# A change to a kernel

A Trainium2 kernel in raw Bass. Each change is traced through the code before it is run; then its result is given, and at the end why.

## The inputs

From the reference program:

~~~python
D_MODEL = 1024
BATCH = 1
SEQ = 512
DEPTH = 2
HEAD_DIM = 64
N_TOK_HEADS = 12
TOK_W = N_TOK_HEADS * HEAD_DIM
N_MEM_HEADS = 4
MEM_W = N_MEM_HEADS * HEAD_DIM
MIX_W = TOK_W + MEM_W
N_MEM = 256
Q_BLOCK = 128
DECAY_LORA = 64
AAA_LORA = 64
GATE_LORA = 128
RWKV_SHIFT_W = 3 * TOK_W + DECAY_LORA + AAA_LORA + GATE_LORA
RWKV_IN_W = RWKV_SHIFT_W + MEM_W
FOX_IN_W = 4 * TOK_W + N_TOK_HEADS + MEM_W
N_EXPERTS = 64
TOP_K = 6
D_EXPERT = 256
D_SHARED = 256
ROUTED_SCALE = 2.5
EXPERT_BLOCK = 128
N_FOX_LAYERS = (DEPTH + 1) // 2
N_RWKV_LAYERS = DEPTH // 2
DEEPNORM_ALPHA = (2 * DEPTH) ** 0.25
DEEPNORM_BETA = (8 * DEPTH) ** -0.25
LN_EPS = 1e-5
GN_EPS = 64e-5
kernel_name = 'hybrid_fox_rwkv7_memxattn_moe_deepnorm'
~~~

The reference program's inputs, by name, type and shape:

~~~text
x: float32 [1, 512, 1024]
mem: float32 [1, 256, 1024]
mem_ln_g: float32 [1024]
mem_ln_b: float32 [1024]
w_mem_kv: float32 [1024, 512]
fox_w_in: float32 [1, 1024, 3340]
fox_b_f: float32 [1, 12]
rwkv_w_in: float32 [1, 1024, 2816]
rwkv_mu: float32 [1, 2560]
rwkv_w0: float32 [1, 768]
rwkv_w2: float32 [1, 64, 768]
rwkv_a0: float32 [1, 768]
rwkv_a2: float32 [1, 64, 768]
rwkv_g2: float32 [1, 128, 768]
rwkv_k_k: float32 [1, 768]
rwkv_k_a: float32 [1, 768]
rwkv_r_k: float32 [1, 12, 64]
rwkv_lnx_g: float32 [1, 768]
rwkv_lnx_b: float32 [1, 768]
w_out: float32 [2, 1024, 1024]
ln1_g: float32 [2, 1024]
ln1_b: float32 [2, 1024]
w_router: float32 [2, 1024, 64]
router_bias: float32 [2, 64]
w_exp_gate: float32 [2, 64, 1024, 256]
w_exp_up: float32 [2, 64, 1024, 256]
w_exp_down: float32 [2, 64, 256, 1024]
w_sh_gate: float32 [2, 1024, 256]
w_sh_up: float32 [2, 1024, 256]
w_sh_down: float32 [2, 256, 1024]
ln2_g: float32 [2, 1024]
ln2_b: float32 [2, 1024]
~~~

## The kernel

This version passes the check below. Parts that the changes do not touch are left out, as marked.

~~~python
from contextlib import ExitStack
import numpy as np
import concourse.bass as bass
from concourse import mybir
F32, BF16, I32, U32 = mybir.dt.float32, mybir.dt.bfloat16, mybir.dt.int32, mybir.dt.uint32
ALU, ACT, AX = mybir.AluOpType, mybir.ActivationFunctionType, mybir.AxisListType
P = 128
D = 1024
T = 512
NT = T // P
KD = D // P
DEPTH = 2
HD = 64
NH = 12
# ... lines 15 to 19 left out
TOPK = 6
FE = 256
# ... lines 22 to 26 left out
PASS_STEPS = 2
BY_VECTOR = 2
BY_TENSOR = TOPK - BY_VECTOR
# ... lines 30 to 33 left out
ALPHA = (2 * DEPTH) ** 0.25
# ... lines 35 to 40 left out
class Chain:
    def __init__(self, eng, sem, start=0):
        self.eng, self.sem, self.n = eng, sem, start
    def inc(self, ins):
        ins.then_inc(self.sem, 1)
        self.n = self.n + 1
        return ins
    def __call__(self, ins):
        self.inc(ins)
        self.eng.wait_ge(self.sem, self.n)
class Phase(ExitStack):
    def __init__(self, nc):
        super().__init__()
        self.nc, self.sems = nc, []
    def sem(self, name):
        self.sems.append(self.nc.alloc_semaphore(name=name))
        return self.sems[-1]
# ... lines 58 to 65 left out
def constants(K, scope):
    nc = K.nc
    def sb(name, shape, dt=F32):
        return scope.enter_context(nc.sbuf_tensor(name, shape, dt))
    K.ident = sb("ident", [P, P])
    K.before = sb("before", [P, P], BF16)
    K.ident16 = sb("ident16", [P, P], BF16)
    K.causal = sb("causal", [P, P], BF16)
    K.upto = sb("upto_f32", [P, P])
    K.ones = sb("ones_f32", [P, P])
    K.heads = sb("heads", [P, P])
    K.masks4 = sb("masks4", [P, 4 * P], BF16)
    K.level = sb("level", [P, 7, P], BF16)
    K.blocks = sb("blocks", [P, P // BW, BW], BF16)
    K.ones16 = sb("ones16", [P, P], BF16)
    K.iota_e = sb("iota_e", [P, E])
    K.iota_s = sb("iota_s", [P, T])
    K.iota_j = sb("iota_j", [P, TOPK])
    K.levels = sb("levels", [P, EXTRA])
    K.rev_e = sb("rev_e", [P, E])
    K.rev_col = sb("rev_col", [P, 1])
    K.rank_at = sb("rank_at", [P, E])
    K.is_sorted = sb("is_sorted", [P, 1])
    K.fixed_rank = sb("fixed_rank", [P, 1])
    K.e_col16 = sb("e_col16", [P, 1], BF16)
    K.slot_cols = sb("slot_cols", [P, NT, PAIRS, 4], BF16)
    K.rank = sb("rank", [P, NT, E])
    K.gates = sb("gates", [P, NT, TOPK])
    K.plan_pair = sb("plan_pair", [1, MAX_PASSES + 4], I32)
    K.plan_level = sb("plan_level", [1, MAX_PASSES + 4], I32)
    K.plan_slot = sb("plan_slot", [1, MAX_PASSES + 4], I32)
    K.plan_end = sb("plan_end", [1, PAIRS], I32)
    K.plan_turns = sb("plan_turns", [1, 1], I32)
    K.plan_expert = sb("plan_expert", [1, E], I32)
    scratch = sb("iota_scratch", [P, T], I32)
    K.constants_made = scope.enter_context(nc.semaphore("constants_made"))
    def make(pool):
        step = Chain(pool, K.constants_made)
# ... lines 104 to 112 left out
        step.inc(pool.affine_select(out=K.ident[:], in_=K.ident[:], compare_op=ALU.not_equal, fill=1.0, base=0,
                                    pattern=[[-1, P]], channel_multiplier=1))
        K.ident_made = step.n
        step.inc(pool.affine_select(out=K.ident16[:], in_=K.ident16[:], compare_op=ALU.not_equal, fill=1.0, base=0,
                                    pattern=[[-1, P]], channel_multiplier=1))
        step.inc(pool.affine_select(out=K.causal[:], in_=K.causal[:], compare_op=ALU.is_ge, fill=-1e30, base=0,
                                    pattern=[[-1, P]], channel_multiplier=1))
        step.inc(pool.affine_select(out=K.upto[:], in_=K.upto[:], compare_op=ALU.is_ge, fill=0.0, base=0,
                                    pattern=[[1, P]], channel_multiplier=-1))
        step.inc(pool.affine_select(out=K.before[:], in_=K.before[:], compare_op=ALU.is_ge, fill=0.0, base=-1,
                                    pattern=[[1, P]], channel_multiplier=-1))
        for dst, pattern, base, mult in (
                (K.iota_s[:], [[1, T]], 0, 0), (K.iota_e[:], [[1, E]], 0, 0), (K.iota_j[:], [[1, TOPK]], 1, 0),
                (K.levels[:], [[SLOTS, EXTRA]], SLOTS, 0), (K.rev_e[:], [[-1, E]], E - 1, 0), (K.rev_col[:], [[0, 1]], E - 1, -1),
                (K.e_col16[:], [[0, 1]], 0, 1), (K.is_sorted[:], [[0, 1]], 0, 1), (K.rank_at[:, 0:FIXED], [[1, FIXED]], 2 * E, 0),
                (K.rank_at[:, FIXED:E], [[2, ROUNDS], [2 * ROUNDS, SORTED_PAIRS // ROUNDS], [1, 2]], 0, 0)):
# ... lines 129 to 155 left out
        K.all_made = step.n
    return make
class FirstPass:
    def __init__(self, K, L, scope):
        def sb(name, shape, dt):
            return scope.enter_context(K.nc.sbuf_tensor(f"first_{name}{L}", shape, dt, side="right"))
        def sem(name):
            return scope.enter_context(K.nc.semaphore(f"first_{name}{L}"))
        self.K = K
        self.x = sb("x", [P, D], F32)
        self.onehot = sb("onehot", [P, NT, 2, SLOTS], BF16)
        self.tok_f, self.tok, self.ahead = sb("tok_f", [P, 1], F32), sb("tok", [P, 1], I32), sb("ahead", [P, 3], I32)
        self.cleared, self.onehot_made, self.slots_made, self.tok_made, self.index_made, self.gathered = (
            sem(n) for n in ("cleared", "onehot_made", "slots_made", "tok_made", "index_made", "gathered"))
        self.slots = K.banks[6][:, 0:4]
    def one_hot(self, dve):
        K = self.K
# ... lines 173 to 182 left out
    def index_rows(self, dve):
        dve.wait_ge(self.slots_made, 1)
        dve.tensor_scalar(self.tok_f[:], self.slots[:, 0:1], float(NOBODY), self.slots[:, 1:2], ALU.add, ALU.add).then_inc(self.tok_made, 1)
        dve.wait_ge(self.tok_made, 1)
        dve.tensor_copy(self.tok[:], self.tok_f[:])
        for a in range(2):
            half = slice(64 * a, 64 * a + 64)
            last = dve.tensor_tensor(self.ahead[half, 0:1], self.slots[half, 2 + a:3 + a], self.tok_f[half, :], ALU.add)
        last.then_inc(self.index_made, 1)
    def gather(self, pool, L):
        K = self.K
# ... lines 194 to 196 left out
        pool.wait_ge(self.index_made, 1)
# ... lines 198 to 200 left out
class SharedExpert:
    def __init__(self, K, L):
        self.room, self.gate_room = ExitStack(), ExitStack()
        scope = self.room
        self.hidden = scope.enter_context(K.nc.sbuf_tensor(f"sh_h{L}", [P, 2, T], F32, side="right"))
        self.w = scope.enter_context(K.nc.sbuf_tensor(f"w_shd{L}", [P, 2, D], F32, side="right"))
        self.src = K.in_["w_sh_down"][L].rearrange("(j p) d -> p j d", p=P)
        self.first = FirstPass(K, L, self.room)
        self.gate = self.gate_room.enter_context(K.nc.sbuf_tensor(f"w_shg{L}", [P, KD * FE], F32, side="right"))
        self.gate_src = K.in_["w_sh_gate"][L].rearrange("(p k) f -> p (k f)", k=KD)
        self.loaded = scope.enter_context(K.nc.semaphore(f"w_shd{L}_loaded"))
        self.gate_loaded = scope.enter_context(K.nc.semaphore(f"w_shg{L}_loaded"))
    def load(self, eng):
        eng.dma_start(self.gate[:], self.gate_src).then_inc(self.gate_loaded, 16)
        eng.dma_start(self.w[:], self.src).then_inc(self.loaded, 16)
def routed_experts_tables(K, L, shared):
    nc, X, XT, ident = K.nc, K.X, K.XT, K.ident
    B = K.banks
    with Phase(nc) as scope:
        def sb(name, shape, dt=F32):
            return scope.enter_context(nc.sbuf_tensor(f"{name}{L}", shape, dt))
        def sem(name):
            return scope.sem(f"route{L}_{name}")
# ... lines 224 to 253 left out
        loaded, up_loaded = sem("loaded"), sem("up_loaded")
# ... lines 255 to 262 left out
        steps = sem("steps")
        with nc.Block() as block:
            @block.sync
            def _(sp):
                sp.dma_start(bias[:, 0, :], K.in_["router_bias"][L:L + 1, :].broadcast_to([P, E])).then_inc(loaded, 16)
# ... lines 268 to 277 left out
            def _(pe):
                def shared_products(gu, j):
# ... lines 280 to 282 left out
                    else:
                        pe.wait_ge(shared.gate_loaded, 16)
# ... lines 285 to 325 left out
            def _(dve):
                step = Chain(dve, steps)
                dve.wait_ge(loaded, 16)
# ... lines 329 to 336 left out
                dve.wait_ge(steps, step.n)
# ... lines 338 to 343 left out
                dve.wait_ge(steps, step.n)
                for t in range(NT):
                    step.inc(dve.tensor_tensor(hotw4[:, t], hot4[:, t], K.iota_j[:].unsqueeze(2).to_broadcast([P, TOPK, E]), ALU.mult))
                dve.wait_ge(steps, step.n)
# ... lines 348 to 361 left out
                step(dve.tensor_reduce(gsum[:, :, 0], K.gates[:], AX.X, ALU.add))
# ... lines 363 to 376 left out
                with nc.allow_low_precision(reason="multiples of 512 up to 2560 are exact in bfloat16"):
                    step.inc(dve.tensor_scalar(K.slot_cols[:, :, :, 2:4], at.rearrange("p t (i a) -> p t i a", a=2), float(T), -float(T), ALU.mult, ALU.add))
                dve.wait_ge(steps, step.n)
# ... lines 380 to 383 left out
                for t in range(NT):
                    step.inc(dve.scalar_tensor_tensor(K.rank[:, t, 0:E], B[5][:, t * E:(t + 1) * E], 1.0, mask[:, t, :], ALU.add, ALU.mult))
                dve.wait_ge(steps, step.n)
                step(dve.tensor_scalar_add(K.rank[:, :, 0:E], K.rank[:, :, 0:E], -1.0))
                shared.first.one_hot(dve)
                cnt = B[5][:, NT * E:(NT + 1) * E].rearrange("p (i a) -> p i a", a=2)
                step(dve.tensor_reduce(most[:, :, 0], cnt, AX.X, ALU.max))
                step(dve.tensor_tensor(over[:], most[:].to_broadcast([P, PAIRS, EXTRA]), K.levels[:].unsqueeze(1).to_broadcast([P, PAIRS, EXTRA]), ALU.is_gt))
                step(dve.tensor_reduce(n_extra[:], over[:], AX.X, ALU.add))
                step(dve.tensor_scalar_add(n_extra[:], n_extra[:], 1.0))
                step(dve.tensor_tensor_scan(end[:], n_extra[:], n_extra[:], 0.0, ALU.add, ALU.bypass))
                step(dve.tensor_scalar(turn[:], K.iota_s[:, 0:MAX_PASSES].rearrange("p (k u) -> p k u", u=2)[:, :, 0],
                                       end[:, PAIRS - 1:PAIRS], None, ALU.is_lt))
                step(dve.tensor_reduce(gsum[:, 0, :], turn[:], AX.X, ALU.add))
                step.inc(dve.tensor_copy(K.plan_turns[:], gsum[0:1, 0, :]))
                step(dve.scalar_tensor_tensor(gsum[:, 1, :], gsum[:, 0, :], 2.0, end[:, PAIRS - 1:PAIRS], ALU.mult, ALU.subtract))
                step(dve.tensor_scalar(end[:, 1:PAIRS], end[:, 1:PAIRS], gsum[:, 1, :], None, ALU.add))
# ... lines 401 to 403 left out
                step(dve.tensor_reduce(plan[:, 0:1], ended[:], AX.X, ALU.add))
                step(dve.tensor_reduce(evens[:], ended[:, 0:PAIRS - 1:2], AX.X, ALU.add))
                step(dve.scalar_tensor_tensor(plan[:, 1:2], evens[:], 2.0, plan[:, 0:1], ALU.mult, ALU.subtract))
                step(dve.tensor_tensor(ended[:], ended[:], end[:, 0:PAIRS - 1], ALU.mult))
                step(dve.tensor_reduce(plan[:, 2:3], ended[:], AX.X, ALU.max))
                step(dve.tensor_tensor(plan[:, 2:3], number, plan[:, 2:3], ALU.subtract))
                dve.tensor_scalar_min(plan[:, 2:3], plan[:, 2:3], float(EXTRA)).then_inc(planned, 1)
                shared.first.index_rows(dve)
# ... lines 412 to 416 left out
def load_expert(K, sp, L, e, slot, a, m):
# ... lines 418 to 420 left out
    sp.dma_start(K.W[:, slot, a, m, :], src).then_inc((K.w_gate, K.w_up, K.w_dn)[m][slot], 16)
def expert_loop(K, L, shared, out=None, next_weights=None):
    nc, B, ident = K.nc, K.banks, K.ident
    with Phase(nc) as scope:
        def sb(name, shape, dt=F32):
            return scope.enter_context(nc.sbuf_tensor(f"{name}{L}", shape, dt))
        def sem(name):
            return scope.sem(f"experts{L}_{name}")
        xt_room = K.XT[:].rearrange("p k t -> p (k t)")
        first = shared.first
        onehot = [first.onehot, sb("onehot1", [P, NT, 2, SLOTS], BF16)]
        tok_f = [first.tok_f, sb("tok_f1", [P, 1])]
        tok = [first.tok, sb("tok1", [P, 1], I32)]
        ahead = [sb("ahead0", [P, 3], I32), first.ahead]
        row = [sb(f"row{s}", [P, 1], I32) for s in range(2)]
        xg = [first.x[:], xt_room[:, D:2 * D]]
        xt = [xt_room[:, (2 + s) * D:(3 + s) * D].rearrange("p (k t) -> p k t", k=KD) for s in range(2)]
# ... lines 438 to 445 stand in the diff
        gathered = [first.gathered, sem("gathered1")]
        x_turned, xt_a, xt_d = sem("x_turned"), sem("xt_a"), sem("xt_d")
# ... lines 448 to 453 stand in the diff
            return eng.value_load(table[0:1, bass.ds(n, 1)] if not isinstance(n, int) else table[0:1, n:n + 1],
                                  min_val=0, max_val=most)
        def through(n, s):
            return 8 * (n - s) + 16
        def held(eng, value):
            return value if isinstance(value, int) else eng.to_reg(value)
# ... lines 460 to 473 left out
        def slot_rows(pe, s, n):
            pair = entry(pe, K.plan_pair, n, PAIRS - 1)
            wait_from(pe, index_made, n)
            pe.wait_ge(onehot_made, n + 1)
            for t in range(NT):
                last = pe.matmul(slots, onehot[s][:, t].rearrange("p a s -> p (a s)"),
# ... lines 480 to 482 left out
        def index_rows(dve, s, dst, n, step):
            dve.wait_ge(slots_made, n + 1)
            wait_from(dve, gathered[s], through(n - 2, s))
            step(dve.tensor_scalar(tok_f[s][:], slots[:, 0:1], float(NOBODY), slots[:, 1:2], ALU.add, ALU.add))
            dve.tensor_copy(tok[s][:], tok_f[s][:])
            for a in range(2):
                half = slice(64 * a, 64 * a + 64)
                last = dve.tensor_tensor(dst[half, :], slots[half, 2 + a:3 + a], tok_f[s][half, :], ALU.add)
            last.then_inc(index_made, 1)
        def gather(pool, s, n):
            value = held(pool, n + 1)
            pool.wait_ge(cleared, 1)
            pool.wait_ge(index_made, value)
# ... lines 496 to 498 left out
        def turn_x(pe, s, n):
            pe.wait_ge(gathered[s], through(n, s))
            xk = xg[s].rearrange("p (q k) -> p k q", k=KD)
            for k in range(KD):
                ins = pe.transpose(B[k // 4][:, (k % 4) * P:(k % 4 + 1) * P], xk[:, k, :], ident[:])
                if k % 4 == 3:
                    ins.then_inc(x_turned, 1)
        def keep_xt(eng, s, n, half):
            eng.wait_ge(x_turned, 2 * n + 1 + half)
            dst = xt_room[:, (2 + s) * D + half * 512:(2 + s) * D + half * 512 + 512]
            if half == 0:
                eng.activation(dst, B[0][:], ACT.Copy).then_inc(xt_a, 1)
            else:
                eng.tensor_copy(dst, B[1][:]).then_inc(xt_d, 1)
        def gate_up(pe, s, n, pair, w):
            pe.wait_ge(xt_a, n + 1)
# ... lines 515 to 520 stand in the diff
                        last = pe.matmul((gate, up)[m][64 * a:64 * a + 64, :], xt[s][:, k, 64 * a:64 * a + 64],
                                         K.W[:, w, a, m, k * FE:(k + 1) * FE], start=(k == 0), stop=(k == KD - 1))
                last.then_inc(done, 1)
        def sigmoid(act, n):
            wait_from(act, hidden_done, n)
            act.wait_ge(gate_done, n + 1)
            act.activation(sig[:], gate, ACT.Sigmoid).then_inc(sigmoid_done, 1)
        def hidden(dve, n, step):
            dve.wait_ge(sigmoid_done, n + 1)
            step(dve.tensor_tensor(gu[:], sig[:], gate, ALU.mult))
            dve.wait_ge(gate_up_done, n + 1)
            dve.tensor_tensor(h[:], gu[:], up, ALU.mult).then_inc(hidden_done, 1)
        def turn_h(pe, n):
            pe.wait_ge(hidden_done, n + 1)
            hk = h[:].rearrange("p (q j) -> p j q", j=2)
            for j in range(2):
                last = pe.transpose(B[3][:, j * P:(j + 1) * P], hk[:, j, :], ident[:])
            last.then_inc(h_turned, 1)
# ... lines 539 to 541 left out
        def down(pe, n, pair, w):
# ... lines 543 to 546 left out
            for half in range(2):
                for j in range(2):
                    for a in range(2):
                        at = j * D + half * 512
                        last = pe.matmul(B[5 + half][64 * a:64 * a + 64, :], ht[:, j, 64 * a:64 * a + 64],
                                         K.W[:, w, a, 2, at:at + 512], start=(j == 0), stop=(j == 1))
                last.then_inc(down_done, 1)
        def keep_y(eng, s, n, half):
            wait_from(eng, stored[s], through(n - 2, s))
            eng.wait_ge(down_done, 2 * n + 1 + half)
            dst = y[s][:, half * 512:half * 512 + 512]
            if half == 0:
                eng.activation(dst, B[5][:], ACT.Copy).then_inc(y_a, 1)
            else:
                eng.tensor_copy(dst, B[6][:]).then_inc(y_d, 1)
        def scatter(pool, s, n):
            value = held(pool, n + 1)
            pool.wait_ge(cleared, 1)
            pool.wait_ge(y_a, value)
            pool.wait_ge(y_d, value)
# ... lines 567 to 572 stand in the diff
                def refill(i, slot):
                    passes = sp.value_load(K.plan_end[0:1, bass.ds(i, 1)], min_val=1, max_val=MAX_PASSES)
                    experts = [sp.value_load(K.plan_expert[0:1, bass.ds(2 * i + 4 + a, 1)], min_val=0, max_val=E - 1) for a in range(2)]
                    used, used2 = held(sp, passes), held(sp, passes * 2)
                    sp.wait_ge(gate_done, 1)
                    sp.wait_ge(gate_done, used)
                    for a in range(2):
# ... lines 580 to 588 left out
                ending.load_early(sp)
# ... lines 590 to 592 left out
                ending.load(sp)
            @block.gpsimd
            def _(pool):
# ... lines 596 to 610 left out
                    pool.wait_ge(gathered[s], all_gathered)
                pool.memset(tok_f[0][:], 0.0).then_inc(ending.y_stored, 1)
            @block.tensor
            def _(pe):
                turn_x(pe, 0, 0)
                slot_rows(pe, 1, 1)
                def one_pass(n, u):
# ... lines 618 to 629 stand in the diff
                        from_slot(0)
                loop(pe, one_pass)
                ending.products(pe)
            @block.scalar
            def _(act):
                keep_xt(act, 0, 0, 0)
                def one_pass(n, u):
# ... lines 637 to 639 left out
                loop(act, one_pass)
                ending.scale(act)
            @block.vector
            def _(dve):
                step = Chain(dve, steps)
                one_hot(dve, 1, 1)
                keep_xt(dve, 0, 0, 1)
# ... lines 647 to 659 stand in the diff
                    dve.tensor_copy(ahead[u][:, 0:2], ahead[1 - u][:, 1:3])
# ... lines 661 to 683 stand in the diff
        self.ln.load(sp)
        if self.next_weights is not None:
            self.next_weights.begin(sp)
    def load(self, sp):
        K, ln = self.K, self.ln
        sp.wait_ge(self.y_stored, 1)
        for t in range(NT):
            sp.dma_start(self.rows[:, t, BY_VECTOR:TOPK], self.y[t][:, BY_VECTOR:TOPK]).then_inc(self.loaded_t[t], 16)
            sp.dma_start(self.rows[:, t, 0:BY_VECTOR], self.y[t][:, 0:BY_VECTOR]).then_inc(self.loaded_v[t], 16)
        if self.out is not None:
            for t in range(NT):
                sp.wait_ge(ln.done, 2 * (t + 1))
# ... lines 696 to 722 stand in the diff
        if self.tiles is not None:
            self.tiles.turn(pe, self.ln, NT - 1)
    def sums(self, dve):
# ... lines 726 to 735 stand in the diff
            for half in range(2):
                dve.wait_ge(self.summed, 2 * t + half + 1)
                x = X[:, t, half * 512:(half + 1) * 512]
                step.inc(dve.tensor_tensor(x, x, B[2 * t + half][:], ALU.add))
            dve.wait_ge(self.added, step.n)
            self.ln.normalize(dve, X[:, t, :], t)
        if self.tiles is not None:
            self.tiles.copy_last(dve)
    def scale(self, act):
        K = self.K
        for t in range(NT):
            for j in range(BY_TENSOR):
                act.activation(self.diagonal[:, t, j, :], K.ident[:], ACT.Copy,
                               scale=K.gates[:, t, BY_VECTOR + j:BY_VECTOR + j + 1]).then_inc(self.diagonals, 1)
# ... lines 750 to 755 left out
class LayerNorm:
    def __init__(self, K, scope, name, g, b, room=None):
        nc = K.nc
        self.src = (g, b)
        if room is not None:
            self.g, self.b = room[:, 0:D], room[:, D:2 * D]
        else:
            self.g = scope.enter_context(nc.sbuf_tensor(f"{name}_g", [P, D], F32))
            self.b = scope.enter_context(nc.sbuf_tensor(f"{name}_b", [P, D], F32))
        self.stats = scope.enter_context(nc.sbuf_tensor(f"{name}_stats", [P, 2, 6], F32))
        four = scope.enter_context(nc.sbuf_tensor(f"{name}_mv", [P, 4], F32))
        self.mv, self.eps, self.rstd = four[:, 0:2], four[:, 2:3], four[:, 3:4]
        self.loaded = scope.sem(f"{name}_loaded")
        self.steps = scope.sem(f"{name}_steps")
        self.normal = scope.sem(f"{name}_normal")
        self.rooted = scope.sem(f"{name}_rooted")
        self.done = scope.sem(f"{name}_done")
    def load(self, eng):
        for dst, src in zip((self.g, self.b), self.src):
            eng.dma_start(dst[:], src.broadcast_to([P, D])).then_inc(self.loaded, 16)
    def normalize(self, dve, x, t):
        step = Chain(dve, self.steps, t * 3)
# ... lines 778 to 782 left out
        if t == 0:
            dve.wait_ge(self.loaded, 32)
# ... lines 785 to 789 left out
        dve.scalar_tensor_tensor(x, x, self.rstd, self.b[:], ALU.mult, ALU.add).then_inc(self.done, 2)
    def root(self, act, t):
        act.wait_ge(self.steps, 3 * t + 2)
        act.activation(self.rstd, self.mv[:, 1:2], ACT.Sqrt, bias=self.eps).then_inc(self.rooted, 1)
class TileTurner:
    def __init__(self, K, scope, name, banks):
        self.K, self.banks = K, banks
        self.turned = scope.sem(f"{name}_turned")
        self.by_act = scope.sem(f"{name}_by_act")
        self.by_dve = scope.sem(f"{name}_by_dve")
    def turn(self, pe, ln, t):
# ... lines 801 to 803 left out
        for half in range(2):
            bank = self.banks[2 * t + half]
            for q in range(4):
                last = pe.transpose(bank[:, q * P:(q + 1) * P], self.K.Xk[:, t, 4 * half + q, :], self.K.ident[:])
            last.then_inc(self.turned, 1)
    def parts(self, t, half):
        dst = self.K.XT[:, 4 * half:4 * half + 4, t * P:(t + 1) * P]
        return dst, self.banks[2 * t + half][:].rearrange("p (q t) -> p q t", q=4)
    def copy(self, act, t):
        for half in range(2 if t < NT - 1 else 1):
            act.wait_ge(self.turned, 2 * t + half + 1)
            act.activation(*self.parts(t, half), ACT.Copy).then_inc(self.by_act, 1)
# ... lines 816 to 822 left out
class Turner:
    def __init__(self, K, scope, name, src, dst, n_tiles, n_blocks=KD, n_banks=4):
        self.n_banks = n_banks
        self.K, self.dst, self.n_tiles, self.n_blocks, self.src = K, dst, n_tiles, n_blocks, src
        self.turned = scope.sem(f"{name}_turned")
        self.by_act = scope.sem(f"{name}_by_act")
        self.by_dve = scope.sem(f"{name}_by_dve")
# ... lines 830 to 843 left out
    def copy_even(self, act):
        for k in range(0, self.n_blocks, 2):
            act.wait_ge(self.turned, k + 1)
            act.activation(self.dst[:, k, :], self.K.banks[k % self.n_banks][:, 0:self.n_tiles * P], ACT.Copy).then_inc(self.by_act, 1)
    def copy_odd(self, dve):
        for k in range(1, self.n_blocks, 2):
            dve.wait_ge(self.turned, k + 1)
            dve.tensor_copy(self.dst[:, k, :], self.K.banks[k % self.n_banks][:, 0:self.n_tiles * P]).then_inc(self.by_dve, 1)
# ... lines 852 to 857 left out
def fox_layer(K, L, j, make_constants):
    nc, B, arena = K.nc, K.banks, K.arena
# ... lines 860 to 877 left out
    with Phase(nc) as scope:
        def sb(name, shape, dt=F32):
            return scope.enter_context(nc.sbuf_tensor(name, shape, dt))
        def sem(name):
            return scope.sem(f"foxin_{name}")
        NB = 4
# ... lines 884 to 893 left out
        loaded = [sem(f"loaded{s}") for s in range(NB)]
# ... lines 895 to 904 left out
        with nc.Block() as block:
            @block.sync
            def _(sp):
                for t in range(NT):
                    sp.dma_start(K.X[:, t, :], K.in_["x"][0, t * P:(t + 1) * P, :]).then_inc(x_loaded[t], 16)
                sp.dma_start(wf[:], w_in[:, :, 4 * TOKW:4 * TOKW + NH]).then_inc(loaded_f, 16)
                sp.dma_start(bf[:], K.in_["fox_b_f"][j].rearrange("(h a) -> h a", a=1)).then_inc(loaded_f, 16)
                for n, (kind, c) in enumerate(chunks):
# ... lines 913 to 922 left out
                    sp.dma_start(wc[n % NB][:], w_in[:, :, c0:c0 + WC]).then_inc(loaded[n % NB], 16)
# ... lines 924 to 933 left out
            def _(pe):
# ... lines 935 to 941 left out
                for n, (kind, c) in enumerate(chunks):
# ... lines 943 to 945 left out
                    else:
                        pe.wait_ge(loaded[n % NB], 16 * (n // NB + 1))
# ... lines 948 to 1038 left out
    with ExitStack() as scope:
        w_out = OutWeights(K, scope, L)
        attention(K, L, pairs, dict(qT=qT, kT=kT, v=v, sgT=sgT, qmT=qmT, probT=probT), w_out)
        shared = SharedExpert(K, L)
        output_projection(K, L, w_out, shared)
    return shared
class BlockSolver:
    def __init__(self, K, sems, name, heads):
        self.K, self.heads, self.name = K, heads, name
        self.rows = (heads.stop - heads.start) * NT * BLOCKS
        self.stored, self.loaded, self.steps, self.solved = (
            sems.sem(f"solver_{x}{name}") for x in ("stored", "loaded", "steps", "solved"))
    def take_room(self, scope):
        def sb(n, size):
            return scope.enter_context(self.K.nc.sbuf_tensor(f"solver_{n}{self.name}", [self.rows, size], F32, side="right"))
        n, self.w_flat, self.term = sb("n", BW * BW), sb("w", BW * BW), sb("t", BW * BW // 4)
        self.n, self.w = (x[:].rearrange("q (r k) -> q r k", r=BW) for x in (n, self.w_flat))
    def load(self, sp):
        sp.wait_ge(self.stored, 16 * BLOCKS)
        sp.dma_start(self.n, self.K.blocks_in[self.heads].rearrange("h c b r k -> (h c b) r k")).then_inc(self.loaded, 16)
# ... lines 1059 to 1063 left out
    def solve(self, eng):
        step = Chain(eng, self.steps)
# ... lines 1066 to 1068 left out
        eng.wait_ge(self.loaded, 16)
# ... lines 1070 to 1079 left out
class Bases:
    def __init__(self, K, R, sems):
        self.K, self.R = K, R
        self.loaded = [sems.sem(f"base_loaded{c}") for c in range(NT)]
        self.turned, self.made = sems.sem("base_turned"), sems.sem("base_made")
    def load(self, sp):
        sp.wait_ge(self.K.solved_stored, 16 * NH)
        for c in range(NT):
            sp.dma_start(self.K.XT[:, 0:GROUPS, c * P:(c + 1) * P],
                         self.K.blocks_out[c].rearrange("b r h k -> (b r) (h k)").rearrange("p (g x) -> p g x", g=GROUPS)).then_inc(self.loaded[c], 16)
    def turn(self, dve, c):
        dve.wait_ge(self.loaded[c], 16)
# ... lines 1092 to 1100 left out
def attention(K, L, pairs, d, w_out, solvers=None, bases=None, first_chunk=None):
    nc, B = K.nc, K.banks
    with Phase(nc) as scope:
        def sb(nm, shape, dt=F32):
            return scope.enter_context(nc.sbuf_tensor(f"att{L}_{nm}", shape, dt))
        def sem(nm):
            return scope.sem(f"att{L}_{nm}")
# ... lines 1108 to 1118 left out
        steps = sem("steps")
# ... lines 1120 to 1124 left out
        with nc.Block() as block:
# ... lines 1126 to 1142 left out
            def _(pe):
# ... lines 1144 to 1164 left out
                def weigh(j, b):
# ... lines 1166 to 1172 left out
                    for e in range(2):
                        h = 2 * i + e
                        last = pe.matmul(B[6 + j % 2][HD * e:HD * e + HD, q0:T], val[:, b, h * HD:(h + 1) * HD],
                                         probT[j % 2][:, e, b, q0:T], start=(b == 0), stop=(b == pair_blocks(j) - 1),
                                         skip_group_check=True)
# ... lines 1178 to 1262 left out
class OutWeights:
    def __init__(self, K, scope, L):
        self.src = K.in_["w_out"][L].rearrange("(k p) n -> p k n", p=P)
        self.tile = scope.enter_context(K.nc.sbuf_tensor(f"w_out{L}", [P, KD, D], F32))
        self.loaded = scope.enter_context(K.nc.semaphore(f"w_out{L}_loaded"))
    def load(self, eng):
        eng.dma_start(self.tile[:], self.src).then_inc(self.loaded, 16)
    def part(self, k, n):
        return self.tile[:, k, n * 512:(n + 1) * 512]
class LateOutWeights:
    ORDER = (6, 7, 0, 1, 2, 3, 4, 5)
    BANKS = (0, 1, 2, 7, 5, 6, 3, 4)
    def __init__(self, K, scope, L, first_six, last_two):
        self.K = K
        self.src = K.in_["w_out"][L].rearrange("(k p) n -> p k n", p=P)
        self.first_six, self.last_two = first_six, last_two
        self.loaded = {k: scope.enter_context(K.nc.semaphore(f"w_out{L}_rows{k}_loaded")) for k in (6, 0, 2, 4)}
    def load_two(self, eng, k):
        room, at = (self.last_two, k - 6) if k >= 6 else (self.first_six, k)
        eng.dma_start(room[:, at:at + 2, :], self.src[:, k:k + 2, :]).then_inc(self.loaded[k], 16)
# ... lines 1283 to 1285 left out
    def await_two(self, pe, k):
        pe.wait_ge(self.loaded[k], 16)
# ... lines 1288 to 1290 left out
def output_projection(K, L, w_out, shared, tiles_ready=0):
    nc, B, X = K.nc, K.banks, K.X
    with Phase(nc) as scope:
# ... lines 1294 to 1297 left out
        made, added = (scope.sem(f"outp{L}_{n}") for n in ("made", "added"))
        with nc.Block() as block:
            @block.sync
            def _(sp):
# ... lines 1302 to 1304 left out
                for t in range(NT):
                    sp.wait_ge(ln.done, 2 * t + 2)
                    sp.dma_start(K.x_rows[t * P:(t + 1) * P, :], X[:, t, :]).then_inc(K.x_stored, 16)
            @block.tensor
            def _(pe):
# ... lines 1310 to 1316 left out
                if tiles_ready:
# ... lines 1318 to 1324 left out
                    pe.wait_ge(added, 3)
                else:
                    pe.wait_ge(w_out.loaded, 16)
                    for t in range(NT):
                        for n in range(2):
                            i = 2 * t + n
                            if i >= 4:
                                pe.wait_ge(added, i - 3)
# ... lines 1333 to 1351 left out
            def _(dve):
                for t in range(NT):
                    for n in range(2):
# ... lines 1355 to 1359 left out
                        dve.scalar_tensor_tensor(xs, xs, ALPHA, bank[:], ALU.mult, ALU.add).then_inc(added, 1)
                    dve.wait_ge(added, 2 * t + 2)
# ... lines 1362 to 1370 left out
def rwkv_layer(K, L, j, finish_last):
    nc, B, arena = K.nc, K.banks, K.arena
# ... lines 1373 to 1390 left out
    R.W = carve(P, (2 * NH, P), rk_at + NH * P)
# ... lines 1392 to 1397 left out
    with ExitStack() as outer:
        def sbo(name, shape, dt=F32):
            return outer.enter_context(nc.sbuf_tensor(f"rwkv_{name}", shape, dt))
# ... lines 1401 to 1406 left out
        with Phase(nc) as scope:
            def sb(name, shape, dt=F32):
                return scope.enter_context(nc.sbuf_tensor(f"rwkv_{name}", shape, dt))
# ... lines 1410 to 1426 left out
    shared = SharedExpert(K, L)
# ... lines 1428 to 1430 left out
class RwkvWeights:
    def __init__(self, K, scope, R, j, g2):
        def sb(name, shape):
            return scope.enter_context(K.nc.sbuf_tensor(f"rin_{name}", shape, F32))
        self.I, self.R, self.j, self.g2 = K.in_, R, j, g2
        self.src = K.in_["rwkv_w_in"][j].rearrange("(p k) n -> p k n", k=KD)
        self.tiles = [sb(f"w{s}", [P, KD, P]) for s in range(WBUFS)]
        self.rows = sb("rows", [N_VEC, P])
        self.loaded = [scope.sem(f"rin_loaded{s}") for s in range(WBUFS)]
        self.small = scope.sem("rin_small")
    def load(self, sp, n):
        col = WC * IN_ORDER[n // 2] + P * (n % 2)
        sp.dma_start(self.tiles[n % WBUFS][:], self.src[:, :, col:col + P]).then_inc(self.loaded[n % WBUFS], 16)
    def begin(self, sp):
        I, j = self.I, self.j
# ... lines 1446 to 1456 left out
def rwkv_inputs(K, R, j, weights, qmT, solvers):
    nc, B = K.nc, K.banks
    with Phase(nc) as scope:
        def sb(name, shape, dt=F32):
            return scope.enter_context(nc.sbuf_tensor(f"rin_{name}", shape, dt))
        def sem(name):
            return scope.sem(f"rin_{name}")
        wc, loaded, small = weights.tiles, weights.loaded, weights.small
# ... lines 1465 to 1476 left out
        made, copied, mixed, steps, vec_t, vec_k, zeroed, bent, gated = (
            sem(n) for n in ("made", "copied", "mixed", "steps", "vec_t", "vec_k", "zeroed", "bent", "gated"))
# ... lines 1479 to 1497 left out
        with nc.Block() as block:
# ... lines 1499 to 1513 left out
            def _(pe):
# ... lines 1515 to 1541 left out
                def diagonal(i):
# ... lines 1543 to 1550 left out
                    for c in range(NT):
                        for e in range(2):
                            half = slice(HD * e, HD * e + HD)
# ... lines 1554 to 1563 left out
                for i in range(n_tiles):
                    pe.wait_ge(loaded[i % WBUFS], 16 * (i // WBUFS + 1))
# ... lines 1566 to 1606 left out
            def _(act):
# ... lines 1608 to 1617 left out
                def gate(_):
# ... lines 1619 to 1665 left out
            def _(dve):
                step = Chain(dve, steps)
                def mix(i):
# ... lines 1669 to 1675 left out
                    dve.scalar_tensor_tensor(dst, dst, R.vec[:, MU + seq[i]:MU + seq[i] + 1], hi[:, 1:T + 1], ALU.mult, ALU.add).then_inc(mixed, 1)
# ... lines 1677 to 1679 left out
                def sums(i):
# ... lines 1681 to 1687 left out
                    dve.wait_ge(steps, step.n)
# ... lines 1689 to 1692 left out
                    dve.tensor_tensor(fa[s][:], fa[s][:], middle[:, 1:NT], ALU.add).then_inc(scanned, 1)
# ... lines 1694 to 1731 left out
def rwkv_chunks(K, R, j, g2, bases, attend, w_out):
    nc, B = K.nc, K.banks
    with Phase(nc) as scope:
        def sb(name, shape, dt=F32):
            return scope.enter_context(nc.sbuf_tensor(f"rck_{name}", shape, dt))
        def sem(name):
            return scope.sem(f"rck_{name}")
        W = [R.W[:, s * NH:(s + 1) * NH, :] for s in range(2)]
        Tm, Xm, QT5, QT6 = R.Tm, R.Xm, R.QT5, R.QT6
        A = sb("A", [P, NH, 3 * P])
        loaded, base_made = sem("loaded"), bases.made
# ... lines 1743 to 1752 left out
        spread, scaled, diag_made, bonus_made, summed, gate_made, outs = (
            sem(n) for n in ("spread", "scaled", "diag_made", "bonus_made", "summed", "gate_made", "outs"))
# ... lines 1755 to 1860 left out
        S = [sb(f"S{s}", [P, TILES, HD]) for s in range(2)]
# ... lines 1862 to 1870 left out
        with nc.Block() as block:
            @block.sync
            def _(sp):
                sp.dma_start(scale_of[:], K.in_["rwkv_lnx_g"][j:j + 1, :].broadcast_to([NH, TOKW]).rearrange("h (i d) -> h i d", i=TILES)).then_inc(loaded, 16)
                sp.dma_start(offset_rows[:], K.in_["rwkv_lnx_b"][j].rearrange("(i d) -> i d", i=TILES)).then_inc(loaded, 16)
# ... lines 1876 to 1881 left out
            def _(pool):
# ... lines 1883 to 1902 left out
                pool.wait_ge(loaded, 32)
# ... lines 1904 to 1914 left out
            def _(pe):
# ... lines 1916 to 2018 left out
                def bonus(c):
                    pe.wait_ge(diag_made, c + 1)
                    pe.wait_ge(scaled, 2 * c + 2)
# ... lines 2022 to 2026 left out
                def gate(c):
                    pe.wait_ge(summed, 2 * c + 2)
# ... lines 2029 to 2041 left out
                pe.wait_ge(loaded, 32)
# ... lines 2043 to 2095 left out
            def _(act):
# ... lines 2097 to 2108 left out
                def keep_deviations(c):
                    wait_from(act, scaled, 2 * c)
# ... lines 2111 to 2220 left out
def shared_state(nc, scope, ins):
    def sb(name, shape, dt=F32):
        return scope.enter_context(nc.sbuf_tensor(name, shape, dt))
    def sem(name):
        return scope.enter_context(nc.semaphore(name))
    K = Names()
    K.nc, K.in_ = nc, ins
    K.banks = [scope.enter_context(nc.psum_tensor(f"bank{i}", [P, 512], F32)) for i in range(8)]
    K.X = sb("X", [P, NT, D])
    K.XT = sb("XT", [P, KD, T])
    K.Xk = K.X[:].rearrange("p t (q k) -> p t k q", k=KD)
    K.W = sb("W", [P, 2, 2, 3, KD * FE])
    K.arena = K.W[:].rearrange("p a b c d -> p (a b c d)")
    K.k_memT = sb("k_memT", [HD, NMH, NMEM])
    K.v_mem = sb("v_mem", [P, NMEM // P, MEMW])
    K.x_rows = nc.dram_tensor("x_rows", [T, D], F32).ap()
    K.y_rows = nc.dram_tensor("y_rows", [TOPK * T, D], F32).ap()
    K.blocks_in = nc.dram_tensor("blocks_in", [NH, NT, BLOCKS, BW, BW], F32).ap()
    K.blocks_out = nc.dram_tensor("blocks_out", [NT, BLOCKS, BW, NH, BW], F32).ap()
    K.solved_stored = sem("solved_stored")
    K.w_gate = [sem("w_gate0"), sem("w_gate1")]
    K.w_up = [sem("w_up0"), sem("w_up1")]
    K.w_dn = [sem("w_dn0"), sem("w_dn1")]
    K.x_stored, K.out_stored = sem("x_stored"), sem("out_stored")
    return K
def decoder_trunk(nc, ins, out):
    with ExitStack() as scope:
        K = shared_state(nc, scope, ins)
        make_constants = constants(K, scope)
        for L in range(DEPTH):
            if L % 2 == 0:
                shared = fox_layer(K, L, L // 2, make_constants)
            else:
                shared = rwkv_layer(K, L, L // 2, lambda weights: expert_loop(K, L - 1, shared, None, weights))
# ... lines 2255 to 2277 left out
~~~

## The check

Each version is built for the chip and then run in the instruction-level simulator with its race detector on. The run must end, and the outputs must be finite and agree with the reference within bounds. A version can fail by a data race, a semaphore race, a deadlock, NaN or inf, wrong values, a read of memory that it has not written, or a refusal by the build. The simulator fills memory that was never written with NaN and refuses most reads of bytes that still belong to an earlier tile.

## Change 1, to the kernel above

~~~diff
--- before.py
+++ after.py
@@ -438,8 +438,8 @@
         y = [xt_room[:, 0:D], sb("y1", [P, D])[:]]
         sig, gu, h = sb("sig", [P, FE]), sb("gu", [P, FE]), sb("h", [P, FE])
         ht = sb("ht", [P, 2, P])
-        ending = Combination(K, L, scope, shared, out, next_weights)
-        slots = B[4][:, 0:4]
+        ending = Combination(K, L, scope, out, next_weights)
+        slots = B[7][:, FE:FE + 4]
         gate, up = B[2][:, 0:FE], B[7][:, 0:FE]
         cleared = sem("cleared")
         onehot_made, slots_made, index_made = first.onehot_made, first.slots_made, first.index_made
@@ -448,6 +448,7 @@
         gate_done, gate_up_done, sigmoid_done, hidden_done = sem("gate_done"), sem("gate_up_done"), sem("sigmoid_done"), sem("hidden_done")
         h_turned, ht_kept, down_done = sem("h_turned"), sem("ht_kept"), sem("down_done")
         y_a, y_d = sem("y_a"), sem("y_d")
+        shared_made, shared_added = sem("shared_made"), sem("shared_added")
         stored = [sem("stored0"), sem("stored1")]
         steps = sem("steps")
         def entry(eng, table, n, most):
@@ -515,6 +516,8 @@
             pe.wait_ge(xt_d, n + 1)
             wait_from(pe, hidden_done, n)
             for m, done in ((0, gate_done), (1, gate_up_done)):
+                if m:
+                    pe.wait_ge(index_made, n + 3 if not early(n) or n else 2)
                 pe.wait_ge((K.w_gate, K.w_up)[m][w], pair * 16 + (K.w_base + 32 - 16 * w))
                 for k in range(KD):
                     for a in range(2):
@@ -567,6 +570,23 @@
             pool.indirect_dma_start(out=K.y_rows, out_offset=bass.IndirectOffsetOnAxis(ap=row[s][:], axis=0),
                                     in_=y[s], in_offset=None,
                                     bounds_check=TOPK * T - 1, oob_is_err=False).then_inc(stored[s], 16)
+        def shared_product(pe, piece):
+            t, half = divmod(piece, 2)
+            if piece == 0:
+                pe.wait_ge(shared.loaded, 16)
+            else:
+                pe.wait_ge(shared_added, piece)
+            for j in range(2):
+                last = pe.matmul(B[4][:], shared.hidden[:, j, t * P:(t + 1) * P], shared.w[:, j, half * 512:(half + 1) * 512],
+                                 start=(j == 0), stop=(j == 1))
+            last.then_inc(shared_made, 1)
+        def add_shared(dve, piece):
+            t, half = divmod(piece, 2)
+            dve.wait_ge(shared_made, piece + 1)
+            x = K.X[:, t, half * 512:(half + 1) * 512]
+            dve.scalar_tensor_tensor(x, x, ALPHA, B[4][:], ALU.mult, ALU.add).then_inc(shared_added, 1)
+        def early(n):
+            return isinstance(n, int)
         with nc.Block() as block:
             @block.sync
             def _(sp):
@@ -618,12 +638,20 @@
                     pair, slot = entry(pe, K.plan_pair, n, PAIRS - 1), entry(pe, K.plan_slot, n, 1)
                     def from_slot(w):
                         gate_up(pe, u, n, pair, w)
-                        if isinstance(n, int) and n == 0:
+                        if early(n):
+                            shared_product(pe, 4 * n)
+                        turn_x(pe, 1 - u, n + 1)
+                        if early(n):
+                            shared_product(pe, 4 * n + 1)
+                        turn_h(pe, n)
+                        if early(n):
+                            shared_product(pe, 4 * n + 2)
+                        if early(n) and n == 0:
                             slot_rows(pe, 0, 2)
-                        turn_x(pe, 1 - u, n + 1)
-                        turn_h(pe, n)
                         slot_rows(pe, 1 - u, n + 3)
                         down(pe, n, pair, w)
+                        if early(n):
+                            shared_product(pe, 4 * n + 3)
                     with pe.If(slot > 0):
                         from_slot(1)
                     with pe.Else():
@@ -647,13 +675,20 @@
                 index_rows(dve, 1, ahead[1][:, 1:2], 1, step)
                 one_hot(dve, 0, 2)
                 one_hot(dve, 1, 3)
-                index_rows(dve, 0, ahead[1][:, 2:3], 2, step)
-                start = step.n
+                start = step.n + 1
                 def one_pass(n, u):
-                    step = Chain(dve, steps, start + n * PASS_STEPS)
+                    step = Chain(dve, steps, start + n * PASS_STEPS - (1 if early(n) and n == 0 else 0))
                     hidden(dve, n, step)
+                    if early(n):
+                        add_shared(dve, 4 * n)
                     keep_xt(dve, 1 - u, n + 1, 1)
+                    if early(n):
+                        add_shared(dve, 4 * n + 1)
                     keep_ht(dve, n)
+                    if early(n):
+                        add_shared(dve, 4 * n + 2)
+                    if early(n) and n == 0:
+                        index_rows(dve, 0, ahead[1][:, 2:3], 2, step)
                     wait_from(dve, stored[u], through(n - 2, u))
                     dve.wait_ge(index_made, n + 3)
                     dve.tensor_copy(row[u][:], ahead[1 - u][:, 0:1])
@@ -661,23 +696,25 @@
                     index_rows(dve, 1 - u, ahead[u][:, 2:3], n + 3, step)
                     one_hot(dve, u, n + 4)
                     keep_y(dve, u, n, 1)
+                    if early(n):
+                        add_shared(dve, 4 * n + 3)
                 loop(dve, one_pass)
                 ending.sums(dve)
     shared.room.close()
 class Combination:
-    def __init__(self, K, L, scope, shared, out, next_weights):
+    def __init__(self, K, L, scope, out, next_weights):
         def sb(name, shape):
             return scope.enter_context(K.nc.sbuf_tensor(f"{name}{L}", shape, F32))
         def sem(name):
             return scope.sem(f"combine{L}_{name}")
-        self.K, self.shared, self.out, self.next_weights = K, shared, out, next_weights
+        self.K, self.out, self.next_weights = K, out, next_weights
         self.rows = K.arena.rearrange("p (t j d) -> p t j d", t=NT, j=TOPK)
         self.y = K.y_rows.rearrange("(j t p) d -> t p j d", j=TOPK, p=P)
         self.diagonal = sb("diagonal", [P, NT, BY_TENSOR, P])
         self.loaded_v = [sem(f"rows_v{t}") for t in range(NT)]
         self.loaded_t = [sem(f"rows_t{t}") for t in range(NT)]
-        self.added, self.diagonals, self.summed, self.scaled, self.y_stored = (
-            sem(n) for n in ("added", "diagonals", "summed", "scaled", "y_stored"))
+        self.added, self.diagonals, self.summed, self.y_stored = (
+            sem(n) for n in ("added", "diagonals", "summed", "y_stored"))
         self.ln = LayerNorm(K, scope, f"ln2_{L}", K.in_["ln2_g"][L:L + 1, :], K.in_["ln2_b"][L:L + 1, :])
         self.tiles = TileTurner(K, scope, f"combine_tiles{L}", K.banks) if out is None else None
     def load_early(self, sp):
@@ -696,27 +733,15 @@
                 sp.dma_start(self.out[0, t * P:(t + 1) * P, :], K.X[:, t, :]).then_inc(K.out_stored, 16)
             sp.wait_ge(K.out_stored, 16 * NT)
     def products(self, pe):
-        B, shared = self.K.banks, self.shared
-        pe.wait_ge(self.scaled, 1)
-        pe.wait_ge(self.diagonals, 1)
-        pe.wait_ge(shared.loaded, 16)
-        def shared_product(t):
-            for half in range(2):
-                for j in range(2):
-                    pe.matmul(B[2 * t + half][:], shared.hidden[:, j, t * P:(t + 1) * P], shared.w[:, j, half * 512:(half + 1) * 512],
-                              start=(j == 0), stop=False)
-        for t in range(NT - 1):
-            shared_product(t)
-        pe.wait_ge(self.diagonals, NT * BY_TENSOR)
+        B = self.K.banks
         for t in range(NT):
-            if t == 1:
-                shared_product(NT - 1)
+            pe.wait_ge(self.diagonals, (t + 1) * BY_TENSOR)
             pe.wait_ge(self.loaded_t[t], 16)
             for half in range(2):
                 for j in range(BY_TENSOR):
                     last = pe.matmul(B[2 * t + half][:], self.diagonal[:, t, j, :],
                                      self.rows[:, t, BY_VECTOR + j, half * 512:(half + 1) * 512],
-                                     start=False, stop=(j == BY_TENSOR - 1))
+                                     start=(j == 0), stop=(j == BY_TENSOR - 1))
                 last.then_inc(self.summed, 1)
             if self.tiles is not None and t:
                 self.tiles.turn(pe, self.ln, t - 1)
@@ -726,10 +751,7 @@
         K, X, B = self.K, self.K.X, self.K.banks
         step = Chain(dve, self.added)
         for t in range(NT):
-            dve.tensor_scalar_mul(X[:, t, :], X[:, t, :], ALPHA).then_inc(self.scaled, 1)
-        for t in range(NT):
             dve.wait_ge(self.loaded_v[t], 16)
-            dve.wait_ge(self.scaled, t + 1)
             for j in range(BY_VECTOR):
                 step(dve.scalar_tensor_tensor(X[:, t, :], self.rows[:, t, j, :], K.gates[:, t, j:j + 1], X[:, t, :],
                                               ALU.mult, ALU.add))
~~~

### Trace

1. The hunks, in order.
- H1: `Combination` loses `shared`; `slots` moves from `B[4][:, 0:4]` to `B[7][:, 256:260]`, beside `up = B[7][:, 0:256]`.
- H2: semaphores `shared_made`, `shared_added`.
- H3: `gate_up` waits on `index_made` before the `up` matmuls.
- H4: `shared_product` writes `B[4]`; `add_shared` computes `X*ALPHA + B[4]`; `early`.
- H5: PE pass reordered, four shared pieces per early pass, `slot_rows(0, 2)` moved after `turn_h`.
- H6: DVE `index_rows(…, 2)` moved into pass 0; `start` and the chain offset change; three `add_shared` calls.
- H7: fourth `add_shared`; `scaled` dropped.
- H8: `products` loses the shared products and the waits on `scaled`, `diagonals >= 1`, `shared.loaded`; `start=(j == 0)`.
- H9: `sums` loses the ALPHA scaling and its waits.

2. Which passes are early? `loop` is left out. Pieces `4n..4n+3` with `t = piece // 2` fill t = 0..3 exactly when n = 0 and 1 are integers. A third integer pass would index t = 4. The steps below take 0 and 1 as early.

3. Counts. The first pass leaves `index_made` = 1 and `slots_made` = 1. `index_rows(n)` waits `slots_made >= n+1` and brings `index_made` to n+1. `slot_rows(n)` waits `index_made >= n`. H3 parses as `(n+3) if (not early(n) or n) else 2`: pass 0 waits 2, pass 1 waits 4, pass 7 waits 10. DVE produces 2 in the prologue, 3 and 4 in pass 0, and n+4 in pass n, so pass n's value n+3 comes from pass n-1. Each increment comes from the DVE queue, one step at a time.

4. Deadlock in pass 0? PE order: `gate_up`, sp0, `turn_x(1)`, sp1, `turn_h`, sp2, `slot_rows(2)`, `slot_rows(3)`, `down`, sp3. DVE order: `hidden`, add0, `keep_xt(1)`, add1, `keep_ht`, add2, `index_rows(2)`, copies, `index_rows(3)`, `one_hot(4)`, `keep_y`, add3.
- `gate_up` needs `index_made` 2, which needs only the prologue's `slot_rows(1)`.
- sp1 needs add0, which follows `hidden` and needs sp0. sp2 needs add1, after `keep_xt` on `x_turned >= 4`, supplied by `turn_x(1)`.
- `slot_rows(2)` needs `index_made` 2 and `onehot_made` 3, both from the prologue.
- `slot_rows(3)` needs 3, from `index_rows(2)`, which needs add2 done, `slots_made` 3 and `gathered[0] >= 16`.
- sp3 needs add2. Pass 1's `up` needs 4, and sp4 needs add3.
Each of the PE waits on DVE listed here is met by a DVE step that needs no later PE work. The gathers wait on `index_made` n+1, and their order in the pool loop is left out; gather 1 needs 2, available from the prologue.

5. The `steps` chain. With s the count after the prologue, `start = s+1`. Pass 0 begins at s and steps three times (`hidden`, two `index_rows`), ending at s+3. Pass 1 begins at s+1+2 = s+3 and ends at s+5 = start + 2·2. The offsets agree with `PASS_STEPS = 2`.

6. Bank 7 now holds `up` and `slots`. The Trainium skill, "PSUM — Partial Sum Buffer", states that two engines on one bank and quadrant collide even at disjoint columns, so four pairs need an order.
- PE writes `up(n)`, DVE reads `slots`: the latest read is `index_rows(n+2)`, whose last instruction raises `index_made` to n+3; H3 waits for it. For pass 0 the read is `index_rows(1)`, value 2. The two earlier reads sit ahead on the strict-FIFO DVE queue, and the first is awaited by `step`.
- PE writes `slots`, DVE reads `up` in `hidden(n)`: `turn_h` waits `hidden_done >= n+1` and precedes both `slot_rows(2)` and `slot_rows(n+3)`. That explains H5's move.
- DVE reads `up(n)` after the previous `slots` write: matmuls complete in program order, and `gate_up_done` rides the last `up` matmul.
- DVE reads `slots` after `up(n)`: `slots_made` rides a later matmul.
Within a pass, ACT reads B[2], B[0] and B[5] in the printed lines, never B[7].

7. Written-bits in bank 7. The `slots` group's start clears the bank's bits. The `up` group is finished and read by then, and the next one opens with `start=(k == 0)` for each half, in separate quadrants. The `up` start clears only bits, after `slots` has been read. No two groups are open together in one quadrant.

8. Bank 4. sp(piece) waits `shared_added >= piece`, and add(piece) waits `shared_made >= piece+1`, so the two strictly alternate, ending at 8 each. Output is 512 fp32 columns, one bank. `add_shared` has one PSUM input and an SBUF output, which is legal for DVE. Piece 0 follows the previous phase's block and waits `shared.loaded >= 16`. `shared.hidden` is written in the routing phase, a block earlier.

9. The moved `index_rows(2)` writes `tok_f[0]`, `tok[0]` and `ahead[1][:, 2:3]`. Gather 0's read of `tok[0]` is covered by `gathered[0] >= through(0,0) = 16`. The reader `ahead[1-u][:, 1:3]` comes after `dve.wait_ge(index_made, n + 3)` = 3, the increment of this very call. `one_hot(4)` overwrites `onehot[0]` after `index_rows(3)` has waited `slots_made >= 4`, so `slot_rows(2)` has read it. In pass 0 `tok_f[0]` is read after `step`.

10. X written early. The earlier reader is the DMA to `K.x_rows`, counted on `x_stored`; the wait on it is left out (lines 194 to 196). add0 follows `hidden(0)`, which descends from `gathered[0]`, and that gather reads `x_rows`, so it must follow the stores. Each half-tile is scaled once. In `sums`, X is read without the `scaled` wait. Is add7 complete? No wait names `shared_added >= 8`. The DVE's `loaded_v[t]` wait descends from `y_stored`, the pool's final waits and the scatters' `y_d`. A `keep_y` of pass 2 or later is behind add7 on the FIFO queue, so its increment implies completion. This needs a pass beyond 1, and `n_extra` gives each pair at least one pass.

11. `products` without `scaled`. That wait kept PE's writes to all banks behind the DVE's loop work. Now `loaded_t[t]` follows `sp.wait_ge(self.y_stored, 1)`, and so the last `keep_y` on both engines. The last `index_rows` precedes that `keep_y` on DVE, and `keep_xt` precedes it as well. `diagonals >= 4(t+1)` puts ACT past its loop and matches `scale`'s four increments per tile. `start=(j == 0)` opens each bank's group. The sum is ALPHA·X + shared + vector rows + tensor rows, as before.

12. Weighing. No printed line gives a cycle, a miscounted value or an unordered bank pair. The riskiest new access is PE's `up` write into bank 7 beside the DVE's `slots` reads, closed by `pe.wait_ge(index_made, n + 3 …)`. Next is `sums` reading X without a direct wait on `shared_added`, where a race report is possible. Extra register waits inside `pe.If` add a small build risk. The version is expected to pass.

Verdict before the run: it passes the check (chance of passing: 77 in 100).

### Result

The version passed the check. It also gave the right result on a Trainium2 chip.

## Why change 1 passed

A near version failed with a data race:

~~~text
PsumBankConflict: PSUM bank conflict (core 0): Activation READ(bank2) and the earlier PE WRITE(bank2) both use PSUM bank 2, partitions 0-31, and nothing orders them: the earlier instruction is PE instruction #899 and engine Activation is only synchronized with PE instructions through #890.
Prior Instruction I-3346 :  PE Matmult out=[dt.float32@bank2_set+256:[[512, 64], [1, 256]]] in=[dt.float32@W_set+3072:[[24576, 128], [1, 256]], dt.float32@XT_set+2560:[[4096, 128], [1, 64]]] start_tensor_calc=False stop_tensor_calc=False tile_size=(128, 64) tile_position=(0, 0) 
[cut]
~~~

From that version to this one (the hunks that bear on the fault; 2 others are left out):

~~~diff
--- before.py
+++ after.py
@@ -440,6 +440,6 @@
         ht = sb("ht", [P, 2, P])
         ending = Combination(K, L, scope, out, next_weights)
-        slots = B[4][:, 0:4]
-        gate, up = B[2][:, 0:FE], B[2][:, FE:2 * FE]
+        slots = B[7][:, FE:FE + 4]
+        gate, up = B[2][:, 0:FE], B[7][:, 0:FE]
         cleared = sem("cleared")
         onehot_made, slots_made, index_made = first.onehot_made, first.slots_made, first.index_made
@@ -517,10 +517,11 @@
             wait_from(pe, hidden_done, n)
             for m, done in ((0, gate_done), (1, gate_up_done)):
+                if m:
+                    pe.wait_ge(index_made, n + 3 if not early(n) or n else 2)
                 pe.wait_ge((K.w_gate, K.w_up)[m][w], pair * 16 + (K.w_base + 32 - 16 * w))
                 for k in range(KD):
                     for a in range(2):
                         last = pe.matmul((gate, up)[m][64 * a:64 * a + 64, :], xt[s][:, k, 64 * a:64 * a + 64],
-                                         K.W[:, w, a, m, k * FE:(k + 1) * FE], start=(k == 0), stop=(k == KD - 1),
-                                         skip_group_check=True)
+                                         K.W[:, w, a, m, k * FE:(k + 1) * FE], start=(k == 0), stop=(k == KD - 1))
                 last.then_inc(done, 1)
         def sigmoid(act, n):
@@ -577,5 +578,5 @@
                 pe.wait_ge(shared_added, piece)
             for j in range(2):
-                last = pe.matmul(B[7][:], shared.hidden[:, j, t * P:(t + 1) * P], shared.w[:, j, half * 512:(half + 1) * 512],
+                last = pe.matmul(B[4][:], shared.hidden[:, j, t * P:(t + 1) * P], shared.w[:, j, half * 512:(half + 1) * 512],
                                  start=(j == 0), stop=(j == 1))
             last.then_inc(shared_made, 1)
@@ -584,5 +585,5 @@
             dve.wait_ge(shared_made, piece + 1)
             x = K.X[:, t, half * 512:(half + 1) * 512]
-            dve.scalar_tensor_tensor(x, x, ALPHA, B[7][:], ALU.mult, ALU.add).then_inc(shared_added, 1)
+            dve.scalar_tensor_tensor(x, x, ALPHA, B[4][:], ALU.mult, ALU.add).then_inc(shared_added, 1)
         def early(n):
             return isinstance(n, int)
@@ -638,6 +639,4 @@
                     def from_slot(w):
                         gate_up(pe, u, n, pair, w)
-                        if early(n) and n == 0:
-                            slot_rows(pe, 0, 2)
                         if early(n):
                             shared_product(pe, 4 * n)
@@ -648,4 +647,6 @@
                         if early(n):
                             shared_product(pe, 4 * n + 2)
+                        if early(n) and n == 0:
+                            slot_rows(pe, 0, 2)
                         slot_rows(pe, 1 - u, n + 3)
                         down(pe, n, pair, w)
~~~

The change needs a free bank for the shared expert's pieces, and the danger is which tenants then share a bank.

The near version gave `B[7]` to the shared product and packed `gate, up = B[2][:, 0:FE], B[2][:, FE:2 * FE]`. `sigmoid` waits only on `hidden_done` and `gate_done`, so ACT reads `gate` while PE goes on to the `up` matmuls. The message names that pair: the Activation read of bank2 and I-3346, writing 256 columns at `bank2_set+256` on 64 partitions. The deciding rule is in the Trainium skill, "PSUM — Partial Sum Buffer": two engines on one bank and quadrant collide even at disjoint columns. The message agrees.

This version keeps `up = B[7][:, 0:FE]`, as the kernel before the change did, and `gate` has `B[2]` to itself within a pass. The sharing moves to `slots = B[7][:, FE:FE + 4]`, read by DVE, and two orders keep PE's writes to one region behind DVE's reads of the other. `pe.wait_ge(index_made, n + 3 if not early(n) or n else 2)` holds the `up` writes behind the latest `slots` reads. `slot_rows(pe, 0, 2)` now follows `turn_h`, whose `hidden_done` wait covers DVE's read of `up`. Dropping either likely gives a bank 7 conflict; not run. `B[4]` alternates through `shared_made` and `shared_added`.

The trace in hindsight. Step 6 decided it: it ordered every PE and DVE pair in bank 7 and noted that ACT's printed PSUM reads avoid that bank, the property the near version lost in bank 2. Step 2 rested on the left-out `loop`, step 3 on the left-out first-pass increments, and step 4 on the pool's gather order. Step 10 rested on the left-out `x_stored` wait and the gather's source, and step 11 on the pool's final waits. The result settles the open doubts for this run: no race on X in `sums`, none against the `x_rows` stores, and the waits inside `pe.If` built.

To carry over. When a change frees a PSUM bank by packing two regions into one bank, list every engine that touches either region and find a semaphore for each cross-engine pair, since disjoint columns in one bank and quadrant still collide. A reader released after the first region's matmuls can overlap the writes to the second unless those writes are ordered after it.
